# A change to a kernel

A Trainium2 kernel in raw Bass. Each change is traced through the code before it is run; then its result is given, and at the end why.

## The inputs

From the reference program:

~~~python
D_MODEL = 1024
BATCH = 1
SEQ = 256
DEPTH = 2
GRID_W = 64
CTX_LEN = 256
N_MIXERS = 2
N_HEADS = 16
HEAD_DIM = D_MODEL // N_HEADS
NA_KH = 8
NA_KW = 16
NA_QCB = NA_KW
NA_KCB = 2 * NA_KW
WA_KV_HEADS = 4
WA_GROUPS = N_HEADS // WA_KV_HEADS
WA_WINDOW = 128
WA_BLOCK = 128
D_FF = 2816
FFN_RES = 0.5
ROPE_BASE = 10000.0
N_MOD = 9
ALPHA = (2 * DEPTH) ** 0.25
BETA = (8 * DEPTH) ** -0.25
LN_EPS = 1e-5
NEG_INF = -1e30
N_NA_LAYERS = (DEPTH + 1) // 2
N_WA_LAYERS = DEPTH // 2
SGU_HEADS = 4
SGU_HEAD_DIM = 64
SGU_W = SGU_HEADS * SGU_HEAD_DIM
CHUNK = 128
FNET_GROUPS = 4
FNET_GROUP_DIM = 64
FNET_W = FNET_GROUPS * FNET_GROUP_DIM
MLA_HEADS = 4
QK_NOPE_DIM = 128
QK_ROPE_DIM = 64
QK_DIM = QK_NOPE_DIM + QK_ROPE_DIM
V_DIM = 128
Q_LORA = 256
KV_LORA = 128
MLA_W = MLA_HEADS * V_DIM
Q_BLOCK = 128
ROPE_THETA = 10000.0
OFF_U = 0
OFF_V = OFF_U + SGU_W
OFF_F = OFF_V + SGU_W
OFF_Q = OFF_F + FNET_W
OFF_KV = OFF_Q + Q_LORA
OFF_KR = OFF_KV + KV_LORA
N_EXPERTS = 16
EPS = 1e-6
def setup_inputs(seed=0):
    out = dict(first_inputs(seed))
    for name, value in second_inputs(seed + 1).items():
        if name != "x":
            out[name + "_2"] = value
    return out
def setup_inputs(seed=0):
    import zlib
    import numpy as np
    out = dict(_drawn_inputs(seed))
    spreads = {}
    factors = {'ctx': 3.528,
     'b_mod': 7.356,
     'na_rpb': 8.0,
     'wa_sinks': 8.0,
     'ctx_2': 3.392,
     'b_ada_2': 4.233,
     'sgu_norm_2': 8.0,
     'b_sgu_2': 8.0,
     'q_lora_norm_2': 8.0,
     'kv_lora_norm_2': 8.0,
     'q_norm_2': 8.0,
     'k_norm_2': 8.0}
    for name, (base, spread) in spreads.items():
        noise = np.random.default_rng([zlib.crc32(name.encode()), seed]).standard_normal(out[name].shape)
        drawn = base * np.exp(spread * noise) if base else spread * noise
        out[name] = __import__('jax').numpy.asarray(drawn.astype(out[name].dtype))
    for name, factor in factors.items():
        out[name] = (out[name] * factor).astype(out[name].dtype)
    return out
~~~

## The kernel

This version passes the check below. Parts that the changes do not touch are left out, as marked.

~~~python
from collections import deque
from contextlib import ExitStack, contextmanager
import numpy as np
import concourse.bass as bass
from concourse import mybir
F32 = mybir.dt.float32
F32R = mybir.dt.float32r
ALU = mybir.AluOpType
ACT = mybir.ActivationFunctionType
AXX = mybir.AxisListType.X
ds = bass.ds
P = 128
D = 1024
KD = D // P
# ... lines 15 to 24 left out
GRID_W = 64
ROWS = S // GRID_W
# ... lines 27 to 30 left out
RPB_W = 2 * NA_KW - 1 + 2 * RPB_PAD
# ... lines 32 to 34 left out
RING = 4
# ... lines 36 to 42 left out
    ((("w_mod", 0, 8, 1, 2, 2), ("w_mod", 1, 0, 1, 2, 2), ("w_mod", 1, 7, 1, 1, 1)), (("w_mod", 1, 3, 1, 2, 2), ("w_mod", 1, 5, 1, 1, 2)),
     (("w_mod", 1, 1, 2, 2, 2), ("w_ada_2", 1, 2, 1, 1, 1)), (("w_mod", 1, 4, 1, 2, 4),)),
    ((("w_ada_2", 1, 0, 2, 2, 2), ("w_mod", 1, 8, 1, 1, 1)), (("w_ada_2", 0, 3, 1, 2, 2), ("w_mod", 1, 6, 1, 1, 2)),
     (("w_ada_2", 0, 0, 2, 2, 2), ("w_ada_2", 1, 5, 1, 1, 1)), (("w_ada_2", 0, 4, 1, 2, 4),)),
    ((("w_ada_2", 0, 2, 1, 2, 5),), (), (("w_ada_2", 0, 5, 1, 2, 5),), ()))
SLICES = {1: (4, 4, 0, 0), 2: (1, 2, 1, 2, 1, 1, 0, 0), 4: (1, 1, 1, 0, 1, 1, 0, 1, 1, 1, 0, 0, 0, 0, 0, 0),
          5: (1, 0, 1, 0, 1, 0, 0, 1, 0, 1, 0, 0, 1, 0, 1, 0, 1, 0, 0, 0)}
MACS_AHEAD = 8
# ... lines 51 to 57 stand in the diff
D_EXP = 512
QK_NOPE, QK_ROPE = 128, 64
MLA_HEADS = 4
QK_DIM = QK_NOPE + QK_ROPE
def table_layout():
    at, out = 0, {}
    for name, width in (("ident", P), ("mean_d", P), ("eps_256", 32), ("mean_128", P), ("mean_192", 32),
                        ("half0", 32), ("half1", 32), ("ones", P), ("rot", P), ("cos", S),
# ... lines 66 to 70 left out
def make_tables():
# ... lines 72 to 74 left out
        at, w = lay[name]
        t[:, at:at + w] = a
    p = np.arange(P)
    put("ident", np.eye(P))
    put("ones", 1.0)
    for name, n in (("mean_d", D), ("eps_256", 256 / RMS_EPS), ("mean_128", 128), ("mean_192", QK_DIM)):
# ... lines 81 to 112 left out
    put("squares", (np.arange(32) >= N_EXP)[None, :] / D)
# ... lines 114 to 125 left out
for _i, _tile in enumerate(VEC_TILES):
# ... lines 127 to 153 left out
        before = dict(self.n)
# ... lines 155 to 167 left out
SEMS = (
# ... lines 169 to 175 left out
    + ["macs_done", "row_summed"]
    + ["act", "dve", "pe_passed", "act_passed",
       "zeroed", "inputs_loaded", "tokens_loaded", "fold_loaded", "tables_loaded", "vec_ready", "cond_ready",
       "out_ready", "out_copied", "gate_row", "gate_moved", "hm_ready", "scaled", "inverse_ready", "xhi_ready", "x_ready", "hidden_ready", "h_ready", "half_made", "lat_ready",
       "centered", "squared", "root_ready", "max_ready", "p_ready", "ao_hi", "stored",
       "bias_loaded", "bias_ready", "exp_ready", "out_half", "score_ready",
       "small_loaded", "ctx_loaded", "moe_in_ready", "q_ready", "ya_ready", "logits_moved", "softmax_in", "softmax_exp",
# ... lines 183 to 188 stand in the diff
    + ["consts_in", "consts_made", "root_made", "token_hi", "tokens_split", "place_ready", "place_turned", "oh_ready", "ohw_ready"]
)
def ffn_loops(riders):
    yield "up", 0, 0, 1, 1, None
    for half, (_, nf) in enumerate(HALVES):
        for kind, first, last, ridden in (("up", 1 - half, nf // 2, riders[2 * half]), ("down", 0, KD // 2, riders[2 * half + 1])):
            for name, l, block, times, conds, reps in ridden:
                yield kind, half, first, times, reps, (name, l, block, conds)
# ... lines 197 to 201 left out
def build(nc, a, out):
    lay, _ = table_layout()
    base = (nc.sbuf_base + 31) // 32 * 32
    top = [base]
    def at(name, shape, dt, offset):
        return nc.alloc_sbuf_tensor_at(name, shape, dt, offset=offset)
# ... lines 208 to 213 left out
    ring_at = top[0]
# ... lines 215 to 220 left out
    big = top[0]
# ... lines 222 to 232 left out
    KB = 1024
    hsum = tmp[:, 3, :]
    vrow = at("vrow", [P, 4, P], F32, big)
    xtok = at("xtok", [P, 4, D], F32, big + 2 * KB)
    hhi = at("hhi", [P, 12, T], F32R, big)
    hlo = at("hlo", [P, 12, T], F32R, big + 24 * KB)
    hm = at("hm", [P, KD, T], F32, big + 48 * KB)
    mrow = at("mrow", [P, MOD_COLS // 4], F32, big + 48 * KB)
    acc = at("acc", [P, 2, MOD_COLS], F32, big + 52 * KB)
    first_row = at("first_row", [P, MOD_COLS // 4], F32, big + 34 * KB)
    ctx_in = at("ctx_in", [P, KD, T], F32, xin_at + 16 * KB)
    aohi = at("aohi", [P, KD, T], F32R, big)
    aolo = at("aolo", [P, KD, T], F32R, big + 16 * KB)
    qW = at("qW", [P, 4, S], F32, big + 32 * KB)
    kW = at("kW", [P, 2, T], F32, big + 36 * KB)
    vF = at("vF", [P, T], F32, big + 40 * KB)
    vW = at("vW", [P, 2, 4, P], F32, big + 42 * KB)
    masked = at("masked", [P, 2, T + 8], F32, big + 46 * KB)
    probW = at("probW", [P, 2, T + 8], F32, big + 51 * KB)
    pTW = at("pTW", [P, 2, 4, S], F32, big + 56 * KB)
    qN = at("qN", [P, 2, T], F32, big + 32 * KB)
    kN = at("kN", [P, 2, T], F32, big + 36 * KB)
    vN = at("vN", [P, 2, 4, P], F32, big + 40 * KB)
    vT = at("vT", [P, T], F32, big + 44 * KB)
    probN = at("probN", [P, 2, T], F32, big + 46 * KB)
    pTN = [at(f"pTN{g}", [P, 2, 4 - 2 * g, S], F32, big + o * KB) for g, o in enumerate((50, 58))]
    gate_row = tables[:, lay["dft_n"][0]:lay["dft_n"][0] + D]
    outT = at("outT", [P, 2, D], F32, big)
    px = at("px", [P, 9, T], F32, big)
    vtok = at("vtok", [P, 4, 2 * P], F32, big + 8 * KB)
    fd = at("fd", [P, 4, 4 * P], F32, big + 12 * KB)
    wsT = tmp[:, 2, :].rearrange("p (h c) -> p h c", c=P)
    kr_raw = tmp[:, 3, :]
    gated = at("gated", [P, 2, 2, P], F32, big + 18 * KB)
    qn = at("qn", [P, 4, T], F32, big + 20 * KB)
    qr = at("qr", [P, 2, T], F32, big + 28 * KB)
    kn = at("kn", [P, 4, T], F32, big + 32 * KB)
    kr = at("kr", [P, 2, T], F32, big + 40 * KB)
    vt = at("vt", [P, 4, T], F32, big + 44 * KB)
    sq = at("sq", [P, 6, T], F32, big + 52 * KB)
# ... lines 273 to 279 stand in the diff
    ohw = tmp
    small_at = top[0]
    mod_ring = at("mod_ring", [P, MOD_RING, MOD_COLS], F32, small_at)
    first_mod = [at(f"first_mod{i}", [P, KD // 2, MOD_COLS], F32, o) for i, o in enumerate(
        (xin_at, xin_at + 16 * KB, small_at, big + 18 * KB))]
    assert small_at + 16 * KB <= nc.sbuf_usable_end
    bt = [at(f"bt{i}", [P, 2, 2, T], F32, small_at + 8 * KB * i) for i in range(2)]
    assert small_at + 16 * KB <= nc.sbuf_usable_end
    wuq = new("wuq", [P, 2, 768])
    wukv = new("wukv", [P, D])
    wsgu = new("wsgu", [P, 4, P])
    bsgu = new("bsgu", [P, 2, P])
    wr = new("wr", [P, KD, N_EXP])
    st = at("st", [P, N_EXP // 2, S], F32, small_at)
    aff = new("aff", [P, 4, 2 * N_EXP])
    top8 = new("top8", [P, 8])
    wr_scaled = new("wr_scaled", [P, 2, KD, 2 * N_EXP])
    spread_cols = new("spread_cols", [P, KD, 4, KD])
    gains = new("gains", [P, 4, KD])
    shifted = new("shifted", [P, 2, N_EXP])
    tok_stat = new("tok_stat", [P, 4, 4])
    oh = at("oh", [P, 4, N_EXP, CAP], F32R, small_at)
    ysb = at("ysb", [P, D], F32, small_at + 8 * KB)
# ... lines 303 to 305 left out
    sg = at("sg", [P, D_EXP], F32, hid_at + 2 * KB)
    def tab(name, *cols):
        at0, w = lay[name]
        return tables[:, at0:at0 + w] if not cols else tables[:, at0 + cols[0]:at0 + cols[1]]
# ... lines 310 to 316 left out
    with ExitStack() as ctx:
        s = {name: ctx.enter_context(nc.semaphore(name)) for name in SEMS}
        bank = [ctx.enter_context(nc.psum_tensor(f"bank{b}", [P, T], F32)) for b in range(8)]
# ... lines 320 to 368 left out
        PAIRS = N_EXP // 2
        PAIR_UNITS = [(kind, i) for i in range(2) for kind in ("gate", "up")] + [("down", i) for i in range(2)]
        LAYER_UNITS = PAIRS * len(PAIR_UNITS)
        def expert_slot(l, p, name):
            u = p * len(PAIR_UNITS) + PAIR_UNITS.index(name)
            return u, RING_SLOTS[l][u % len(RING_SLOTS[l])]
        def expert_full(l, p, name):
# ... lines 376 to 382 stand in the diff
            done = l * N_EXP + 2 * p + i + 1
            if kind == "gate":
                return [(s["gate_used"], done)]
            if kind == "up":
                return [(s["up_used"], done)]
            lat = l * PAIRS + p + 1
            return [(s[f"down_used{i}"], lat), (s[f"down_used{2 + i}"], lat)]
        @block.sync
        def _(sp):
            n = Counts(s)
            unit_no = [0]
            def unit(src, width):
                slot = unit_no[0] % RING
                unit_no[0] += 1
                sp.wait_ge(*n.next("split_ready"))
                kt, cols = src.shape[1], src.shape[2]
                dst = raw[:, slot, 0:kt * cols].rearrange("p (k c) -> p k c", k=kt)
                sp.dma_start(dst, src).then_inc(s[f"raw_full{slot}"], 16)
            def up_down(w_in, w_out, riders, after_three=None):
                wi = w_in.rearrange("(k p) n -> p k n", p=P)
                wo = w_out.rearrange("(k p) n -> p k n", p=P)
                for kind, half, start, times, reps, rider in ffn_loops(riders):
                    f0, nf = HALVES[half]
                    with n.loop(sp, times, dict(split_ready=4 * reps)) as i:
# ... lines 407 to 418 left out
            def columns(w, tiles):
                view = w.rearrange("(k p) n -> p k n", p=P)
                with n.loop(sp, tiles // 4, dict(split_ready=4)) as i:
                    for j in range(4):
                        unit(view[:, :, ds(i * 512 + j * P, P)], 1024)
            sp.wait_ge(*n.next("zeroed"))
            for name in ("c", "c_ctx", "c_2", "c_ctx_2"):
                tile, row, cnt = VEC[name]
                src = a[name] if name in ("c_ctx", "c_ctx_2") else a[name][0]
                sp.dma_start(vrow[row:row + cnt, tile, :], src.rearrange("(r c) -> r c", c=P)).then_inc(s["inputs_loaded"], 16)
            sp.dma_start(tables[:, 0:P], a["tables"][:, 0:P]).then_inc(s["inputs_loaded"], 16)
            first = a["w_mod"][0].rearrange("(h k p) n -> h p k n", k=KD // 2, p=P)
            def first_block(i):
                for half in range(2):
                    sp.dma_start(first_mod[2 * i + half][:, :, :], first[half][:, :, i * MOD_COLS:(i + 1) * MOD_COLS])\
                        .then_inc(s[f"mod_first{2 * i + half}"], 16)
            first_block(0)
            for g, name in enumerate(("x", "ctx")):
                sp.dma_start(xtok[:, 2 * g:2 * g + 2, :],
                             a[name][0].rearrange("(t p) d -> p t d", p=P)).then_inc(s["tokens_loaded"], 16)
            def scale_and_tables():
                at0 = lay["fold"][0]
                sp.dma_start(tables[:, at0:], a["tables"][:, at0:]).then_inc(s["fold_loaded"], 16)
                first_block(1)
                sp.dma_start(tables[:, P:at0], a["tables"][:, P:at0]).then_inc(s["tables_loaded"], 16)
            for l in range(DEPTH):
# ... lines 445 to 448 left out
                if l == 0:
                    w = a["na_w_qkv"][0].rearrange("(k p) n -> p k n", p=P)
                    with n.loop(sp, 2, dict(split_ready=12)) as i:
                        for j in range(4):
                            for part in range(3):
                                unit(w[:, :, ds(i * 512 + (j * P + part * D), P)], 1024)
                    columns(a["na_w_o"][0], KD)
                else:
                    w = a["wa_w_qkv"][0].rearrange("(k p) n -> p k n", p=P)
                    def two_queries(j):
                        slot = unit_no[0] % RING
                        unit_no[0] += 1
                        sp.wait_ge(*n.next("split_ready"))
                        dst = raw[:, slot, :].rearrange("p (k c) -> p k c", k=KD)
                        for e, head in enumerate(two_heads(j)):
                            sp.dma_start(dst[:, :, e * HD:(e + 1) * HD], w[:, :, head * HD:(head + 1) * HD]).then_inc(s[f"raw_full{slot}"], 16)
                    def keys_or_values(first):
                        unit(w[:, :, D + first * P:D + (first + 1) * P], 1024)
# ... lines 467 to 470 left out
                    for step_no in sorted(WA_COMING):
# ... lines 472 to 474 left out
                        elif first == 0:
# ... lines 476 to 478 left out
            for l in range(DEPTH):
# ... lines 480 to 483 left out
                issued, ring = n.n["split_ready"], RING_SLOTS[l]
                for u in range(LAYER_UNITS):
                    p, (kind, i) = u // len(PAIR_UNITS), PAIR_UNITS[u % len(PAIR_UNITS)]
                    e, slot = 2 * p + i, ring[u % len(ring)]
                    if u >= len(ring):
                        for sem, value in expert_used(l, u - len(ring)):
                            sp.wait_ge(sem, value)
                    elif u == 0:
                        sp.wait_ge(s["units_done"], RING + issued - (KD - 1))
                    elif slot == 0:
# ... lines 494 to 503 stand in the diff
                        for sem, value in expert_used(l, u):
                            sp.wait_ge(sem, value)
            for half in range(2):
                for t, key in enumerate(("out_ready", "out_copied")):
                    sp.wait_ge(*n.next(key))
                    part = slice(half * 512, (half + 1) * 512)
                    sp.dma_start(out[0, t * P:(t + 1) * P, part], outT[:, t, part]).then_inc(s["stored"], 16)
            sp.wait_ge(*n.next("stored", 4 * 16))
        @block.tensor
        def _(pe):
# ... lines 514 to 525 left out
            def unit():
                slot = use_no[0] % RING
                use_no[0] += 1
                pe.wait_ge(*n.next("split_ready:use"))
                return slot
            def mod_step(b, k, weights, name="w_mod"):
                cond = conds[:, int(name == "w_ada_2")]
                four = weights.rearrange("p (j q c) -> p q j c", j=2, q=4)
                for q in range(4):
                    pe.matmul(bank[b][32 * q:32 * q + 32, 0:MOD_COLS // 4], cond[:, k, :], four[:, q],
                              start=(k == 0), stop=(k == KD - 1), skip_group_check=True).then_inc(s[f"mod_used{q}"], 1)
            def turn_row(b, row, read=None):
                for j in range(2):
                    mm = pe.matmul(bank[b][:, 8 * j:8 * j + 8], row[:, j * P:(j + 1) * P], tab("fold"), start=True, stop=True,
                                   skip_group_check=True)
# ... lines 541 to 557 left out
            def product(b, slot, kt, k0, hi, lo, cols, first, last, x_wait=False, done="units_done", w0=0):
                for k in range(kt):
                    if x_wait:
                        pe.wait_ge(*n.next("x_ready"))
                    wh, wl = (w[:, slot, (w0 + k) * P:(w0 + k + 1) * P] for w in (whi, wlo))
# ... lines 563 to 574 left out
            def sum_row(conds_n):
                pe.wait_ge(*n.next("macs_done", conds_n * KD))
                acquire(6)
                for g in range(conds_n):
                    four = acc[:, g, :].rearrange("p (j q c) -> p q j c", j=2, q=4)
                    for q in range(4):
                        mm = pe.matmul(bank[6][32 * q:32 * q + 32, 0:MOD_COLS // 4], tab("pick", 1 - g, 33 - g), four[:, q],
                                       start=(g == 0), stop=(g == conds_n - 1), skip_group_check=True)
# ... lines 583 to 589 left out
            def first_products(banks, all_cols, before):
# ... lines 591 to 594 left out
                for k in range(KD):
                    pe.wait_ge(s["x_ready"], before + k + 1)
                    for b, slot in zip(banks, slots):
                        cols = all_cols[b] if isinstance(all_cols, tuple) else all_cols
                        wh, wl = (w[:, slot, k * P:(k + 1) * P] for w in (whi, wlo))
# ... lines 600 to 609 left out
            def mean_of(g):
# ... lines 611 to 614 left out
                for j, x in enumerate(summed):
                    mm = pe.matmul(bank[b][:, GROUPS[g]], tab("mean_d"), x[:, GROUPS[g]], start=(j == 0), stop=(j == len(summed) - 1))
                mm.then_inc(s[f"bank_ready{b}"], 1)
            def half_squares(g):
                acquire(5)
                for k in range(KD):
                    pe.wait_ge(*n.next("squared"))
                    for c in (2 * g, 2 * g + 1):
                        mm = pe.matmul(bank[5][32 * c:32 * c + 32, 0:P], tab("mean_d")[:, 0:32], hm[:, k, c * P:(c + 1) * P],
                                       start=(k == 0), stop=(k == KD - 1), skip_group_check=True)
                        if k == KD - 1:
                            mm.then_inc(s[f"square_sum{c}"], 1)
            def half_root(g):
# ... lines 628 to 630 left out
                for c in (2 * g, 2 * g + 1):
                    mm = pe.matmul(bank[b][:, c * P:(c + 1) * P], tab("ident")[rows, 32 * c:32 * c + 1].broadcast_to([HD, P]),
                                   tmp[rows, 0, 0:P], start=True, stop=True, skip_group_check=True)
# ... lines 634 to 636 left out
            def stop_by_halves(tiles, lat_banks, ctx_banks, hi, lo, turn=None):
                slots = []
                for parts, b in zip(tiles, lat_banks):
                    acquire(b)
                    for j, (k0, kt) in enumerate(parts):
# ... lines 642 to 646 left out
                for i, (parts, b) in enumerate(zip(tiles, ctx_banks)):
                    acquire(b)
                    for j, (k0, kt) in enumerate(parts):
                        slot, last = slots[i * len(parts) + j], j == len(parts) - 1
                        if i + j == 0:
                            product(b, slot, 3, k0, hi, lo, CTX, True, False, done=None)
                            mean_of(0)
                            product(b, slot, kt - 3, k0 + 3, hi, lo, CTX, False, last, w0=3)
# ... lines 655 to 755 left out
                    mm = pe.matmul(bank[4][:, c * P:(c + 1) * P], tab("ident")[0:32 * len(tiles), 32 * c:32 * c + 1].broadcast_to([32 * len(tiles), P]),
                                   tmp[0:32 * len(tiles), 0, 0:P], start=True, stop=True, skip_group_check=True)
# ... lines 758 to 792 left out
            def neighbourhood():
                def scores(n_):
# ... lines 795 to 800 left out
                    for e in range(2):
                        rows = slice(e * HD, (e + 1) * HD)
                        t = 2 * g + tt
                        pe.matmul(bank[3 + e][:, 0:nk * P], qN[rows, pair % 2, t * P:(t + 1) * P], kN[rows, pair % 2, T - nk * P:T],
                                  start=True, stop=True, skip_group_check=True).then_inc(s["bank_ready4" if e else "score_ready"], 1)
# ... lines 806 to 857 left out
            def window():
# ... lines 859 to 861 left out
                def scores(n_):
                    j, tt = n_ // 2, n_ % 2
                    if tt == 0:
                        pe.wait_ge(s["q_ready"], rope0 + ROPED.index(("q", j)) + 1)
                    acquire(3)
                    acquire(4)
                    for e in range(2):
                        rows = slice(e * HD, (e + 1) * HD)
                        pe.matmul(bank[3 + e][:, :], qW[rows, j % 4, tt * P:(tt + 1) * P], kW[rows, j // 4, :],
                                  start=True, stop=True, skip_group_check=True).then_inc(s["bank_ready4" if e else "score_ready"], 1)
# ... lines 872 to 989 left out
            for l in range(DEPTH):
# ... lines 991 to 997 left out
                def head_sums(b, terms, c):
                    for j in range(len(terms(0))):
                        for hh in range(MLA_HEADS):
                            lhs, rhs = terms(hh)[j]
                            mm = pe.matmul(bank[b][32 * hh:32 * hh + 32, c], lhs, rhs, start=(j == 0), stop=(j == len(terms(0)) - 1),
                                           skip_group_check=True)
# ... lines 1004 to 1078 left out
                def scores(n_):
# ... lines 1080 to 1083 left out
                    for e in range(2):
                        pe.matmul(bank[3 + e][:, 0:nk * P], qn[:, 2 * pair + e, q], kn[:, 2 * pair + e, keys], start=True, stop=False,
                                  skip_group_check=True)
                    for e in range(2):
                        rows = slice(e * HD, (e + 1) * HD)
                        pe.matmul(bank[3 + e][:, 0:nk * P], qr[rows, pair, q], kr[rows, pair, keys], start=False, stop=True,
                                  skip_group_check=True).then_inc(s["bank_ready4" if e else "score_ready"], 1)
# ... lines 1091 to 1112 left out
                def router_consts():
# ... lines 1114 to 1119 left out
                    for k in range(KD):
                        mm = pe.matmul(bank[1][:, 64:64 + 4 * KD], tab("place", P - 16 * k, 2 * P - 16 * k),
                                       spread_cols[:, k, :, :].rearrange("p a j -> p (a j)"), start=(k == 0), stop=(k == KD - 1), skip_group_check=True)
                    mm.then_inc(s["consts_made"], 1)
                def token_sums(k):
# ... lines 1125 to 1127 left out
                    for tt in tts:
                        pe.matmul(bank[4][32 * tt:32 * tt + 32, 0:P], wr_scaled[:, tt // 2, k, :], h[:, k, tt * P:(tt + 1) * P],
                                  start=(k == 0), stop=False, skip_group_check=True)
                    pe.wait_ge(*n.next("squared"))
                    for tt in tts:
                        mm = pe.matmul(bank[4][32 * tt:32 * tt + 32, 0:P], tab("squares"), tmp[:, k % 4, tt * P:(tt + 1) * P],
                                       start=False, stop=(k == KD - 1), skip_group_check=True)
                        if k == KD - 1:
                            mm.then_inc(s[f"sums_done{tt}"], 1)
                def turn_tokens(i):
# ... lines 1138 to 1143 left out
                    for j in range(4):
                        mm = pe.transpose(bank[b][:, j * P:(j + 1) * P], h[:, half * 4 + j, tt * P:(tt + 1) * P], tab("ident"))
# ... lines 1146 to 1151 left out
                for n_, (pair, g, tt, nk, last) in enumerate(steps):
                    if n_ == 1:
                        router_consts()
                    for e in range(2):
                        pe.wait_ge(*n.next("p_ready"))
                        acquire(5 + e)
                        for kt in range(nk):
                            mm = pe.transpose(bank[5 + e][:, kt * P:(kt + 1) * P], prob2[:, e, kt * P:(kt + 1) * P], tab("ident"))
# ... lines 1160 to 1172 left out
                    if tt:
# ... lines 1174 to 1178 left out
                        for e in range(2):
                            hh = 2 * pair + e
                            for kt in range(nk):
                                mm = pe.matmul(bank[7 if e else 2][:, g * S:(g + 1) * S], vt[:, 4 - nk + kt, hh * P:(hh + 1) * P], pT2[:, e, kt, :],
                                               start=(kt == 0), stop=(kt == nk - 1), skip_group_check=True)
# ... lines 1184 to 1199 left out
                pe.transpose(bank[4][:, 0:32 * len(tts)], tmp[0:32 * len(tts), 0, 0:P], tab("ident")[0:32 * len(tts), 0:32 * len(tts)])\
# ... lines 1201 to 1205 left out
                for t in range(2):
                    mm = pe.transpose(bank[4][0:32 * groups, t * P:(t + 1) * P],
                                      aff[:, t * groups:(t + 1) * groups, :].rearrange("p g e -> p (g e)"), tab("ident"))
# ... lines 1209 to 1214 left out
                for t in range(2):
                    mm = pe.transpose(bank[2][:, t * 64:t * 64 + rows], tmp[0:rows, 2, t * P:(t + 1) * P], tab("ident")[0:rows, 0:rows])
# ... lines 1217 to 1232 left out
                def turn_places():
                    pe.wait_ge(*n.next("ohw_ready", len(tts)))
                    for c in range(PAIRS // 2):
                        b = 2 + c % 2
                        acquire(b)
                        for pp in range(2):
                            for t in range(2):
                                for g in range(groups):
                                    p = 2 * c + pp
                                    mm = pe.matmul(bank[b][g * HD:(g + 1) * HD, pp * S + t * P:pp * S + (t + 1) * P],
                                                   ohw[:, 2 * g + t, p * HD:(p + 1) * HD], tab("ident"), start=True, stop=True, skip_group_check=True)
# ... lines 1244 to 1246 left out
                def gate_up(p, i):
                    acquire(i)
                    slots = []
                    for kind in ("gate", "up"):
                        pe.wait_ge(*expert_full(l, p, (kind, i)))
                        slots.append(expert_slot(l, p, (kind, i))[1])
                    for j in range(KD):
                        for g in range(groups if p + i == 0 else 0):
                            pe.wait_ge(*placed[g, j])
                        for part, done in enumerate(("gate_used", "up_used")):
                            mm = pe.matmul(bank[i][part * HD:part * HD + ns, :], gathered[l][:, j, 2 * p + i, 0:ns],
                                           experts[slots[part]][:, j * 512:(j + 1) * 512],
                                           start=(j == 0), stop=(j == KD - 1), skip_group_check=True)
                            if j == KD - 1:
                                mm.then_inc(s[done], 1)
                def turn():
                    pe.wait_ge(*n.next("hid_ready", 2))
                    acquire(0)
                    for j in range(4):
                        mm = pe.transpose(bank[0][:, j * P:(j + 1) * P], hid[:, :].rearrange("p (a j) -> p j a", j=4)[:, j, :], tab("ident"))
                    mm.then_inc(s["hid_turned"], 1)
                def down(p):
                    evacuated(0)
                    acquire(2)
# ... lines 1271 to 1279 stand in the diff
                                g, part = (t // 2, half) if ctx_too else (0, t // 2)
                                mm = pe.matmul(bank[2 + part][t * CAP:(t + 1) * CAP, :], hidT[:, j, i * HD + g * CAP:i * HD + (g + 1) * CAP],
                                               experts[slots[i]][:, j * D + part * 512:j * D + (part + 1) * 512],
                                               start=(j == 0), stop=(j == 3), skip_group_check=True)
                                if j == 3 and half == groups - 1:
                                    mm.then_inc(s[f"down_used{t}"], 1)
                def spread_gate():
                    for half in range(2):
                        acquire(2 + half)
                        for j in range(4):
                            mm = pe.matmul(bank[2 + half][:, j * P:(j + 1) * P],
                                           mod[:, MOD_IN[2 + l], 5 * KD + 4 * half + j, 0:1].broadcast_to([P, P]), tab("ident"),
                                           start=(j == 0), stop=(j == 3), skip_group_check=True)
                        mm.then_inc(s["gate_row"], 1)
                def residual_rows():
                    for half in range(2):
# ... lines 1296 to 1303 stand in the diff
                        if t == 0:
                            evacuated(2 + half)
                        mm = pe.matmul(bank[4 + r][:, :], st[0:HD, p, t * P:(t + 1) * P], ysb[0:HD, half * 512:(half + 1) * 512],
                                       start=False, stop=(p == PAIRS - 1), skip_group_check=True)
                        if p == PAIRS - 1:
                            mm.then_inc(s[f"bank_ready{4 + r}"], 1)
                def combine(p, rounds):
                    if not ctx_too:
                        add_outputs(p, rounds)
                        return
                    for r in rounds:
# ... lines 1315 to 1319 left out
                        for kk in range(2):
                            k = 2 * r + kk
                            for g in range(groups):
                                b = ((5, 6), (7, 4))[r % 2][g]
                                mm = pe.matmul(bank[b][:, kk * S:(kk + 1) * S], ysb[g * HD:(g + 1) * HD, k * P:(k + 1) * P],
                                               st[g * HD:(g + 1) * HD, p, :], start=True, stop=True, skip_group_check=True)
                                if kk == 1:
                                    mm.then_inc(s[f"bank_ready{b}"], 1)
                for p in range(PAIRS):
# ... lines 1329 to 1338 left out
                    down(p)
                combine(PAIRS - 1, range(4))
        @block.scalar
        def _(act):
# ... lines 1343 to 1351 left out
            def split():
# ... lines 1353 to 1355 left out
                slot = split_no[0] % RING
                split_no[0] += 1
                act.wait_ge(*n.next(f"raw_full{slot}", 16 * (loads.popleft() if loads else 1)))
                act.wait_ge(*n.next("units_done:free"))
                act.activation(whi[:, slot, :], raw[:, slot, :], ACT.Copy).then_inc(*n.mark("hi_ready"))
# ... lines 1361 to 1367 left out
            def condition(name):
                tile, row, cnt = VEC[name]
                src = vec[:, tile, row:row + 2 * KD].rearrange("p (g k) -> p k g", g=2)
                own()
                act.activation(conds[:, int(name != "c"), :, 0:2], src, ACT.Silu).then_inc(*n.mark("cond_ready"))
# ... lines 1373 to 1390 left out
            def input_of(src, scale, bias, cols, split_too=True):
                groups = [(g, c) for g, c in enumerate(GROUPS) if c.start < cols.stop]
                written = []
                for k in range(KD + 1):
                    if k < KD:
                        act.wait_ge(*n.next("scaled"))
                        for g, c in groups:
                            x = 1.0 if scale is None else scale(k, g)
                            act.activation(hm[:, k, c], src[:, k, c], ACT.Identity, bias=bias(k, g), scale=x)\
# ... lines 1400 to 1404 left out
            def halves_modulated(m, scale):
                for g, c in enumerate(GROUPS):
# ... lines 1407 to 1439 left out
            def up_down(cols, riders, next_loads=()):
                for kind, half, start, times, reps, rider in ffn_loops(riders):
# ... lines 1442 to 1444 left out
                    last = next_loads and (kind, half) == ("down", 1)
                    assert not last or times == 1
                    for runs in (times,):
                        with n.loop(act, runs, strides(reps, **{f"bank_read{b}": reps for b in used}, **{f"bank_read{b}": 1 for b in [6, 7] * m},
                                                       **{f"mod_used{q}": KD * (m and not on_dve) for q in range(4)}, row_summed=4 * on_dve)):
                            for step_no in range(2 * reps):
# ... lines 1451 to 1453 left out
                                if cols.stop == T and (kind, half) == ("down", 1) and step_no == 2 * reps - 2:
# ... lines 1455 to 1485 left out
            def neighbourhood():
# ... lines 1487 to 1505 left out
                for n_ in range(STEPS):
                    pair, g, tt, nk = step(n_)
                    for e in range(2):
                        act.wait_ge(*n.filled(5 + e))
                        src = bank[5 + e][:, 0:nk * P].rearrange("p (k q) -> p k q", q=P)
                        act.activation(pTN[g][:, e, :, tt * P:(tt + 1) * P], src, ACT.Copy).then_inc(*n.mark(f"bank_read{5 + e}"))
# ... lines 1512 to 1524 left out
            def window():
# ... lines 1526 to 1549 left out
                for n_ in range(WA_STEPS):
                    j, tt = n_ // 2, n_ % 2
                    for e in range(2):
                        act.wait_ge(*n.filled(5 + e))
                        src = bank[5 + e][:, :].rearrange("p (k q) -> p k q", q=P)
                        act.activation(pTW[:, e, :, tt * P:(tt + 1) * P], src, ACT.Copy).then_inc(*n.mark(f"bank_read{5 + e}"))
# ... lines 1556 to 1587 left out
            for name, src in (("b_ada", a["b_ada_2"].rearrange("l (r c) -> (l r) c", c=P)), ("sgu", a["sgu_norm_2"].rearrange("l (r c) -> (l r) c", c=P)),
# ... lines 1589 to 1591 left out
                act.dma_start(vrow[row:row + cnt, tile, :], src).then_inc(s["inputs_loaded"], 16)
            for name, src in (("qr", a["q_norm_2"][:, P:QK_DIM]), ("kr", a["k_norm_2"][:, P:QK_DIM])):
                tile, row, cnt = VEC[name]
                for e in range(2):
                    act.dma_start(vrow[row:row + cnt, tile, e * HD:(e + 1) * HD], src).then_inc(s["inputs_loaded"], 16)
# ... lines 1597 to 1645 left out
            def copy(b, dst, src):
                act.wait_ge(*n.filled(b))
                act.activation(dst, src, ACT.Copy).then_inc(*n.mark(f"bank_read{b}"))
            n.next("h_ready", 7)
            for l in range(DEPTH):
# ... lines 1651 to 1732 left out
                for n_, (pair, g, tt, nk, last) in enumerate(steps):
                    for e in range(2):
                        act.wait_ge(*n.filled(5 + e))
                        src = bank[5 + e][:, 0:nk * P].rearrange("p (k q) -> p k q", q=P)
                        act.activation(pT2[:, e, 0:nk, tt * P:(tt + 1) * P], src, ACT.Copy).then_inc(*n.mark(f"bank_read{5 + e}"))
# ... lines 1738 to 1758 left out
                act.activation(std, bank[4][:, N_EXP:32 * nt:32], ACT.Sqrt, bias=eps_rms).then_inc(*n.mark("root_made"))
# ... lines 1760 to 1762 left out
                act.activation(aff[:, 0:nt, 0:N_EXP], aff[:, 0:nt, 0:N_EXP], ACT.Exp).then_inc(*n.mark("softmax_exp"))
                for i in range(2 * nt):
                    tt, half, b = i // 2, i % 2, 5 + i % 3
                    act.wait_ge(*n.filled(b))
                    src = bank[b][:, :].rearrange("p (a j) -> p j a", j=KD)
                    dst = (slice(0, P), slice(0, KD), tt, slice(half * HD, (half + 1) * HD))
                    act.activation(token_parts[l][2][dst], src, ACT.Copy, scale=inverse[:, tt:tt + 1]).then_inc(*n.mark("act"))
                    act.activation(token_parts[l][0][dst], src, ACT.Copy, scale=inverse[:, tt:tt + 1]).then_inc(*n.mark("token_hi"))
# ... lines 1771 to 1843 left out
        def _(dve):
# ... lines 1845 to 1852 left out
            def split():
# ... lines 1854 to 1856 left out
                slot = split_no[0] % RING
# ... lines 1858 to 2304 left out
            def copy(b, dst, src, key=None):
                dve.wait_ge(*n.filled(b))
                own()
                dve.tensor_copy(dst, src).then_inc(*n.mark(key or f"bank_read{b}"))
            own()
            dve.sem_inc(*n.mark("h_ready"))
            for l in range(DEPTH):
# ... lines 2312 to 2408 left out
                for n_, (pair, g, tt, nk, last) in enumerate(steps):
# ... lines 2410 to 2416 left out
                    if n_ == 1:
                        dve.wait_ge(*n.next("consts_made"))
                        dve.tensor_copy(shifted[:, :, :], bank[1][:, 0:2 * N_EXP].rearrange("p (g e) -> p g e", g=2)).then_inc(*n.mark("dve"))
# ... lines 2420 to 2443 left out
                dve.tensor_tensor(A.rearrange("p (t g) e -> p t g e", t=2),
                                  bank[4][:, 0:32 * nt].rearrange("p (g t e) -> p t g e", t=2, e=32)[:, :, :, 0:N_EXP],
                                  inverse.rearrange("p (g t) -> p t g", t=2).unsqueeze(3).broadcast_to([P, 2, groups, N_EXP]), ALU.mult).then_inc(*n.mark("bank_read4"))
                own()
                for g in range(groups):
                    x = aff[:, g:nt:groups, 0:N_EXP]
                    dve.tensor_tensor(x, x, shifted[:, g, :].unsqueeze(1).broadcast_to([P, 2, N_EXP]), ALU.add).then_inc(*n.mark("dve"))
# ... lines 2451 to 2453 left out
                dve.tensor_tensor(A, A, peak.unsqueeze(2).broadcast_to([P, nt, N_EXP]), ALU.subtract).then_inc(*n.mark("logits_moved"))
# ... lines 2455 to 2459 left out
                dve.tensor_tensor(A, A, total.unsqueeze(2).broadcast_to([P, nt, N_EXP]), ALU.mult).then_inc(*n.mark("softmax_in"))
# ... lines 2461 to 2478 left out
                for tt in tts:
                    at0 = tt % 2 * 64 + tt // 2 * 32
                    dve.tensor_tensor(oh[:, tt, :, :], bank[2][:, at0:at0 + N_EXP].unsqueeze(2).broadcast_to([P, N_EXP, CAP]),
                                      tab("slots").unsqueeze(1).broadcast_to([P, N_EXP, CAP]), ALU.is_equal).then_inc(*n.mark("oh_ready"))
# ... lines 2483 to 2511 left out
                for p in range(PAIRS):
# ... lines 2513 to 2526 left out
                    if ctx_too:
                        n.next("bank_read2")
                        dve.tensor_copy(ysb[0:nt * CAP, 512:D], bank[3][P - nt * CAP:P, :]).then_inc(*n.mark("bank_read3"))
# ... lines 2530 to 2550 left out
        def _(pool):
# ... lines 2552 to 2588 left out
            with n.loop(pool, 2, dict(bank_read7=4, bias_loaded=8 * 64, bias_ready=8)) as i:
                for f in range(4):
                    pool.wait_ge(*n.peek("bank_read7", -1))
                    for e in range(2):
                        for t in range(2):
                            for r2 in range(2):
# ... lines 2595 to 2598 left out
                                src = bass.AP(rpb.tensor, rows.offset, [[1, GRID_W], [RPB_W, ROWS], [1, GRID_W]])
                                pool.dma_start(bt[f % 2][r2 * GRID_W:(r2 + 1) * GRID_W, e, t, 0:S].rearrange("p (r c) -> p r c", c=GRID_W),
                                               src).then_inc(s["bias_loaded"], 16)
# ... lines 2602 to 2619 left out
            for l in range(DEPTH):
                if l:
                    pool.wait_ge(*n.next("h_ready", 2))
                for dst, src in (
# ... lines 2624 to 2629 left out
                    pool.dma_start(dst, src).then_inc(s["small_loaded"], 16)
# ... lines 2631 to 2647 left out
                for tt in range(2 * groups):
                    pool.wait_ge(*n.next("oh_ready"))
                    pool.tensor_tensor(ohw[:, tt, :].rearrange("p (e s) -> p e s", s=CAP), oh[:, tt, :, :].bitcast(F32),
                                       aff[:, order.index(tt), 0:N_EXP].unsqueeze(2).broadcast_to([P, N_EXP, CAP]), ALU.mult).then_inc(s["ohw_ready"], 1)
# ... lines 2652 to 2669 left out
~~~

## The check

Each version is built for the chip and then run in the instruction-level simulator with its race detector on. The run must end, and the outputs must be finite and agree with the reference within bounds. A version can fail by a data race, a semaphore race, a deadlock, NaN or inf, wrong values, a read of memory that it has not written, or a refusal by the build. The simulator fills memory that was never written with NaN and refuses most reads of bytes that still belong to an earlier tile.

## Change 1, to the kernel above

~~~diff
--- before.py
+++ after.py
@@ -51,7 +51,7 @@
 SQUARES_BEFORE = 4 * 2 * KD + 2 * KD + KD
 UNIT = 1024
 IN_W = 1216
-RING_SLOTS = ((5, 6, 0, 1, 2, 3, 4), (7, 5, 6, 0, 1, 2, 3, 4))
+RING_SLOTS = ((5, 6, 0, 1, 2, 3, 4), (7, 5, 6, 0, 1, 2, 3, 4, 8))
 EXPERT_UNIT = 4096
 N_EXP = 16
 CAP = 32
@@ -183,6 +183,7 @@
        "slots_ready", "gate_used", "up_used", "silu_ready", "hid_ready", "hid_turned", "kv_ready", "rope_half", "mixed", "gate_root"]
     + [f"expert_full{r}" for r in range(len(RING_SLOTS[1]))]
     + [f"down_used{t}" for t in range(4)]
+    + ["last_down", "h_free"]
     + [f"st_done{g}" for g in range(2)]
     + [f"sums_done{c}" for c in range(T // P)]
     + [f"square_sum{c}" for c in range(T // P)]
@@ -273,7 +274,7 @@
     prob2 = at("prob2", [P, 2, T], F32, big + 52 * KB)
     pT2 = at("pT2", [P, 2, 4, S], F32, big + 56 * KB)
     gathered = [at(f"gathered{l}", [P, KD, N_EXP, (2 - l) * CAP], F32, big) for l in range(DEPTH)]
-    experts = [at(f"experts{r}", [P, EXPERT_UNIT], F32, o) for r, o in enumerate([ring_at + 16 * KB * r for r in range(5)] + [big + 48 * KB, big + 32 * KB, big + 16 * KB])]
+    experts = [at(f"experts{r}", [P, EXPERT_UNIT], F32, o) for r, o in enumerate([ring_at + 16 * KB * r for r in range(5)] + [big + 48 * KB, big + 32 * KB, big + 16 * KB, base])]
     tokens = [at(f"tokens{l}", [P, KD, 2, 4 - 2 * l, P], F32R, big) for l in range(DEPTH)]
     tokens_f = [at(f"tokens_f{l}", [P, KD, 2, 4 - 2 * l, P], F32, big) for l in range(DEPTH)]
     token_parts = [(tokens[l][:, :, 0], tokens[l][:, :, 1], tokens_f[l][:, :, 1]) for l in range(DEPTH)]
@@ -376,7 +377,7 @@
             u, slot = expert_slot(l, p, name)
             earlier = 0
             if l and slot in RING_SLOTS[0]:
-                earlier = len(range(RING_SLOTS[0].index(slot), LAYER_UNITS, len(RING_SLOTS[0])))
+                earlier = len(range(RING_SLOTS[0].index(slot), LAYER_UNITS - 1, len(RING_SLOTS[0])))
             return s[f"expert_full{slot}"], 16 * (earlier + u // len(RING_SLOTS[l]) + 1)
         def expert_used(l, u):
             p, (kind, i) = u // len(PAIR_UNITS), PAIR_UNITS[u % len(PAIR_UNITS)]
@@ -494,10 +495,16 @@
                         sp.wait_ge(s["split_ready"], RING + issued)
                     elif slot == 1:
                         sp.wait_ge(s["units_done"], RING + issued)
+                    elif slot == 8:
+                        sp.wait_ge(s["h_free"], 1)
                     if kind == "down":
                         src = a["w_down_2"][l, e].rearrange("(p j) d -> p (j d)", p=P)
                     else:
                         src = a["w_gate_2" if kind == "gate" else "w_up_2"][l, e].rearrange("(p j) f -> p (j f)", p=P)
+                    if u == LAYER_UNITS - 1:
+                        for j in range(4):
+                            sp.dma_start(experts[slot][:, j * D:(j + 1) * D], src[:, j * D:(j + 1) * D]).then_inc(s["last_down"], 16)
+                        continue
                     sp.dma_start(experts[slot][:, :], src).then_inc(s[f"expert_full{slot}"], 16)
                 if l < DEPTH - 1:
                     for u in range(LAYER_UNITS - len(ring), LAYER_UNITS):
@@ -1271,9 +1278,12 @@
                     acquire(3)
                     slots = []
                     for i in range(2):
-                        pe.wait_ge(*expert_full(l, p, ("down", i)))
+                        if 2 * p + i < N_EXP - 1:
+                            pe.wait_ge(*expert_full(l, p, ("down", i)))
                         slots.append(expert_slot(l, p, ("down", i))[1])
                     for j in range(4):
+                        if p == PAIRS - 1:
+                            pe.wait_ge(s["last_down"], 16 * (4 * l + j + 1))
                         for half in range(groups):
                             for t in range(4):
                                 i = t % 2
@@ -1296,8 +1306,9 @@
                         for t in range(2):
                             acquire(4 + 2 * half + t)
                             for j in range(4):
-                                pe.matmul(bank[4 + 2 * half + t][:, j * P:(j + 1) * P], h[:, 4 * half + j, t * P:(t + 1) * P], tab("ident"),
-                                          start=(j == 0), stop=False, skip_group_check=True)
+                                mm = pe.matmul(bank[4 + 2 * half + t][:, j * P:(j + 1) * P], h[:, 4 * half + j, t * P:(t + 1) * P], tab("ident"),
+                                               start=(j == 0), stop=False, skip_group_check=True)
+                    mm.then_inc(s["h_free"], 1)
                 def add_outputs(p, rounds):
                     for r in rounds:
                         half, t = r // 2, r % 2
~~~

### Trace

1. The hunks, in order.
 - `RING_SLOTS[1]` gains slot 8, a ring of nine.
 - `SEMS` gains `last_down` and `h_free`; the existing comprehension adds `expert_full8`.
 - `experts` gains `experts8` at `base`, 4096 F32 = 16 KiB per partition.
 - `expert_full` counts layer 0's earlier loads over `LAYER_UNITS - 1`.
 - SP: slot 8's first load waits `h_free` >= 1. Unit 47 of each layer is split into four DMAs of [128, 1024], each incrementing `last_down` by 16, then `continue`.
 - PE `down`: expert 15 skips its `expert_full` wait; at p = 7 each j waits `last_down` >= 16(4l + j + 1).
 - PE `residual_rows`: the matmul is bound to `mm`, and the last one increments `h_free`.

2. Slot arithmetic. `LAYER_UNITS` is 8 * 6 = 48. In layer 0, unit 47 has 47 % 7 = 5, so it uses slot 3. In layer 1, 47 % 9 = 2, so it uses slot 6. Unit 47 is p = 7, `("down", 1)`, expert 15. The skip `2 * p + i < N_EXP - 1` fails only for 15, so exactly that unit loses its `expert_full` wait.

3. Does `earlier` still match the increments? Slot 3, index 5: `range(5, 47, 7)` is 5, 12, 19, 26, 33, 40, six loads, and unit 47 no longer increments `expert_full3`. Slot 4, index 6: 6 to 41, six loads. Slots 5, 6, 0, 1 and 2 start at 0 to 4 and end at 42 to 46, seven each. Layer 1's first slot 3 unit is u = 6, which waits 16 * (6 + 0 + 1) = 112; SP has given 96 in layer 0 and 16 now. Slot 8 and slot 7 are not in `RING_SLOTS[0]`, so they start at 0 and their first waits are for 16. The counts agree.

4. Reuse of slots in layer 1. At u = 9 SP waits `expert_used(1, 0)`; at u = 17, slot 8 again, it waits for unit 8, p = 1 `("gate", 1)`: `gate_used` >= 16 + 2 + 1 + 1 = 20. PE increments `gate_used` once per expert, so 20 is expert 3 of layer 1. That is the reader of unit 8. At u = 47 it waits for unit 38, p = 6 `("gate", 1)`, `gate_used` >= 16 + 12 + 2 = 30. Slot 6's old data is therefore consumed before the four pieces write it. In layer 0, unit 47 waits for unit 40, `("down", 0)` of p = 6: `down_used0` and `down_used2` >= 7. Those fire at j == 3 of p = 6. The four pieces come after this wait, so reuse is ordered.

5. The layer boundary. `range(LAYER_UNITS - len(ring), LAYER_UNITS)` in layer 0 includes 47, with waits on `down_used1` and `down_used3` >= 8. Those increments follow PE's j = 3 matmuls, issued after the wait for 64. This edge holds against later overwrites of slot 3.

6. What lies at `base`? The lines that allocate from `top = [base]` are left out. The name `h_free` and `h` as a KD * T * 4 = 16 KiB tile fit, but the first allocation is not printed. If it is `h`, the last printed PE read is in `residual_rows`, before `h_free`. The increment sits on the engine instruction itself, on half = 1, t = 1, j = 3. The Trainium skill's TensorE page says matmuls complete in program order, so that increment covers all sixteen reads. Token sums and transposes of `h` come before the expert loop on the same queue. The ScalarE squares of `h` are ordered through `squared`, which PE awaits.

7. Could `h_free` deadlock? SP first needs it at u = 8, p = 1 `("gate", 1)`. PE awaits u = 8 in `gate_up(1, 1)`, so `residual_rows` has to be issued before that. Its call is left out. It must precede `add_outputs(0, ...)`, but whether it comes at p = 0 cannot be read. No cycle is visible in the printed lines. Whether layer 0 also calls it is unprinted too; that would satisfy the wait early.

8. Operands of the split load. `src` is [128, 4096] from `(p j) d -> p (j d)` with j = 4; each slice is [128, 1024], and the destination `experts[slot][:, j * D:(j + 1) * D]` has the same shape. PE reads `j * D + part * 512` for part 0 and 1, so step j reads exactly piece j. Four pieces cover all 4096 columns. The shapes are legal.

9. Now `last_down`. SP issues four DMAs back to back with no wait between them:
 `sp.dma_start(experts[slot][:, j * D:(j + 1) * D], ...).then_inc(s["last_down"], 16)`.
 PE then waits 16, 32, 48, 64 in layer 0 and 80, 96, 112, 128 in layer 1. Does the value 16 mean that piece 0 has landed? Sixteen can be reached by piece 0's sixteen +1 writes, or by, say, fifteen from piece 0 and one from piece 1. The skill's DMA page says each participating SDMA engine posts its own +1, that engines finish independently, and that completion is not FIFO per issuing engine. It names this case: with two DMAs in flight on one semaphore, a wait for the earlier multiple can pass before that DMA has landed; one semaphore per in-flight slot is the rule.

10. Does some other line order the pieces? Between them SP issues only the next `dma_start`. PE's wait for piece 0 has no companion, as `expert_full` is skipped for expert 15. The `("down", 0)` wait concerns expert 14 in another slot. So at j = 0 the matmuls with t = 1 and t = 3 read `experts3[:, 0:1024]` under a wait that mixed increments can meet. Only the final value, 64 or 128, is sound, as it needs all four.

11. Contrast with the multi-DMA waits around it. `raw_full{slot}` takes two DMAs in `two_queries`, and the reader awaits `16 * loads.popleft()`, whose queued values are left out. `mod_first{2 * i + half}` gives each piece its own semaphore. `stored` is awaited for 4 * 16, the full sum. None of these closes the partial waits on `last_down`.

12. Is the first use met in layer 0? Yes: unit 47 of layer 0 goes through the same branch, p = 7, l = 0, long before slot 8 exists. Even if the simulator lands pieces in order, the partial wait is unsound by construction, and the unordered read of the piece is its consequence. Numbers would probably be right on a schedule with in-order landing.

13. Weighing. Counts, slots, shapes and reuse all close. The placement of `residual_rows` and the tile at `base` stay unseen, and both matter only in layer 1. The certain fault is the set of four in-flight DMAs sharing `last_down` with waits on intermediate multiples of 16, met first in layer 0 at p = 7, j = 0. The forecast is a semaphore race, with a data race on `experts3` as the alternative name for the same hole.

Verdict before the run: it fails with a semaphore race (chance of passing: 12 in 100).

### Result

The version failed with a semaphore race.

~~~text
SemaphoreRace: PE (I-13034) waits for semaphore $204 last_down >= 16, which can be met by SP (I-1385) (incremented it to 16) and also by SP (I-1388) (incremented it to 64): on hardware the wait may pass after either.
~~~

## Trying a fix

Step 9 found this. PE I-13034 is the `last_down` >= 16 wait at j = 0; SP I-1385 brings 16 and SP I-1388 brings 64, all unordered on $204. A repair needs one semaphore per piece, so that each wait counts the whole of its piece's increments.

~~~diff
--- before.py
+++ after.py
@@ -184,5 +184,5 @@
     + [f"expert_full{r}" for r in range(len(RING_SLOTS[1]))]
     + [f"down_used{t}" for t in range(4)]
-    + ["last_down", "h_free"]
+    + [f"last_down{j}" for j in range(4)] + ["h_free"]
     + [f"st_done{g}" for g in range(2)]
     + [f"sums_done{c}" for c in range(T // P)]
@@ -504,5 +504,5 @@
                     if u == LAYER_UNITS - 1:
                         for j in range(4):
-                            sp.dma_start(experts[slot][:, j * D:(j + 1) * D], src[:, j * D:(j + 1) * D]).then_inc(s["last_down"], 16)
+                            sp.dma_start(experts[slot][:, j * D:(j + 1) * D], src[:, j * D:(j + 1) * D]).then_inc(s[f"last_down{j}"], 16)
                         continue
                     sp.dma_start(experts[slot][:, :], src).then_inc(s[f"expert_full{slot}"], 16)
@@ -1284,5 +1284,5 @@
                     for j in range(4):
                         if p == PAIRS - 1:
-                            pe.wait_ge(s["last_down"], 16 * (4 * l + j + 1))
+                            pe.wait_ge(s[f"last_down{j}"], 16 * (l + 1))
                         for half in range(groups):
                             for t in range(4):
~~~

Each `last_down{j}` gets 16 per layer, and PE waits 16, then 32. Layer 1's increments follow SP's boundary wait on `down_used1` and `down_used3` >= 8, hence PE's layer 0 waits. Three more semaphores should fit. The remaining risk is `experts8` at `base`: the allocation there and the call of `residual_rows` are not printed, and the first fault may have hidden a data race there. Chance of passing: 77 in 100.

The patched version passed the check.

The pass confirms the repair for the simulator's schedule; the patched version was not run on a chip. The patch cures the fault: each piece's wait now counts all the increments of its own DMA, and PE can still start on piece 0 before the other three land. It gives up only three more semaphores. The risk at `base`, a guess at left-out lines, brought no report.

## Why change 1 failed

The deciding rule is on the Trainium skill's DMA page: the engines of a DMA finish independently, so DMAs in flight on one semaphore mix their increments, and an intermediate multiple of 16 vouches for no particular piece. Before the change, unit 47 was one DMA, and PE awaited its full count on `expert_full3` in layer 0 and, in the ring of eight, where 47 % 8 = 7, on `expert_full4` in layer 1. With the change, by that page, a chip could read columns before they land. No run shows this.

The trace in hindsight. The forecast was right. Steps 9 and 10 decided it, and step 12 placed it correctly in layer 0.

Recounted, slots 3 and 6 for unit 47, the six and seven loads per slot, 112 for slot 3, and the waits 20, 30, 7 and 8 hold.

Step 6 rested on left-out lines for the tile at `base`, and step 7 for where `residual_rows` is called. The patched version keeps slot 8, `h_free`, the `LAYER_UNITS - 1` count and the skipped wait, and it passed with them. Step 12's remark that numbers would probably be right is a guess that no run tested.

To carry over. When one load is split into several DMAs so that a consumer can start on the first piece, check every increment that a partial wait does not count: it must be ordered after that wait, or after the increments that the wait counted. Pieces in flight together therefore need a semaphore each; if they share one, only the full total shows that their data has landed. Later loads may use the same semaphore again once they are ordered so, as layer 1's loads do here.
